# A change to a kernel

A Trainium2 kernel in Tile. Each change is traced through the code before it is run; then its result is given, and at the end why.

## The inputs

From the reference program:

~~~python
D_MODEL = 1024
BATCH = 1
SEQ = 512
DEPTH = 2
GRID_W = 64
N_MIXERS = 2
NA_HEADS = 16
NA_HEAD_DIM = D_MODEL // NA_HEADS
NA_ROWS_MAX = 8
NA_KW = 16
NA_QB = 16
NA_KC = NA_QB + NA_KW
NEG_INF = -1e30
RW_HEAD = 64
RW_HEADS = D_MODEL // RW_HEAD
RW_DECAY_LORA = max(32, int(round(1.8 * D_MODEL ** 0.5 / 32)) * 32)
RW_ICLR_LORA = max(32, int(round(1.8 * D_MODEL ** 0.5 / 32)) * 32)
RW_GATE_LORA = max(32, int(round(0.6 * D_MODEL ** 0.8 / 32)) * 32)
RW_GN_EPS = 64e-5
D_FF = 2816
LN_EPS = 1e-5
DN_ALPHA = (2 * DEPTH) ** 0.25
DN_BETA = (8 * DEPTH) ** -0.25
kernel_name = "hybrid_natten_rwkv7_macaron_deepnorm"
_drawn_inputs = setup_inputs
def setup_inputs(seed: int = 0) -> dict:
    key = jax.random.key(seed)
    ks = iter(jax.random.split(key, 32))
    D, F = D_MODEL, D_FF
    n_a = (DEPTH + 1) // 2
    n_b = DEPTH // 2
    nrm = lambda shape, s: jax.random.normal(next(ks), shape, jnp.float32) * s
    return {
        'x': nrm((BATCH, SEQ, D), 1.0),
        'ffn_w_in': nrm((DEPTH, 2, D, 2 * F), D ** -0.5),
        'ffn_w_out': nrm((DEPTH, 2, F, D), F ** -0.5 * DN_BETA),
        'ln_g': 1.0 + nrm((DEPTH, 3, D), 0.02),
        'ln_b': nrm((DEPTH, 3, D), 0.02),
        'na_w_qkv': nrm((n_a, D, 3 * D), D ** -0.5),
        'na_b_qkv': nrm((n_a, 3 * D), 0.02),
        'na_rpb': nrm((n_a, NA_HEADS, 2 * NA_ROWS_MAX - 1, 2 * NA_KW - 1), 0.02),
        'na_w_o': nrm((n_a, D, D), D ** -0.5 * DN_BETA),
        'na_b_o': nrm((n_a, D), 0.02),
        'rw_mix': jax.random.uniform(next(ks), (n_b, 6, D), jnp.float32),
        'rw_w_rkv': nrm((n_b, 3, D, D), D ** -0.5),
        'rw_w0': jax.random.uniform(next(ks), (n_b, 2, D), jnp.float32, -6.0, 0.0),
        'rw_w1': nrm((n_b, 2, D, RW_DECAY_LORA), D ** -0.5),
        'rw_w2': nrm((n_b, 2, RW_DECAY_LORA, D), 0.5 * RW_DECAY_LORA ** -0.5),
        'rw_a0': nrm((n_b, 2, D), 0.1),
        'rw_a1': nrm((n_b, 2, D, RW_ICLR_LORA), D ** -0.5),
        'rw_a2': nrm((n_b, 2, RW_ICLR_LORA, D), 0.5 * RW_ICLR_LORA ** -0.5),
        'rw_g1': nrm((n_b, D, RW_GATE_LORA), D ** -0.5),
        'rw_g2': nrm((n_b, RW_GATE_LORA, D), RW_GATE_LORA ** -0.5),
        'rw_k_k': 0.85 + nrm((n_b, D), 0.02),
        'rw_k_a': 1.0 + nrm((n_b, D), 0.02),
        'rw_r_k': nrm((n_b, RW_HEADS, RW_HEAD), 0.1),
        'rw_lnx_g': 1.0 + nrm((n_b, D), 0.02),
        'rw_lnx_b': nrm((n_b, D), 0.02),
        'rw_w_out': nrm((n_b, D, D), D ** -0.5 * DN_BETA),
    }
def setup_inputs(seed=0):
    import zlib
    import numpy as np
    out = dict(_drawn_inputs(seed))
    spreads = {}
    factors = {'na_b_qkv': 6.971,
     'na_rpb': 33.338,
     'na_b_o': 3.519,
     'rw_w1': 8.0,
     'rw_w2': 8.0,
     'rw_a0': 7.185,
     'rw_k_k': 64.0,
     'rw_k_a': 8.0,
     'rw_lnx_g': 28.653,
     'rw_lnx_b': 27.211}
    for name, (base, spread) in spreads.items():
        noise = np.random.default_rng([zlib.crc32(name.encode()), seed]).standard_normal(out[name].shape)
        drawn = base * np.exp(spread * noise) if base else spread * noise
        out[name] = __import__('jax').numpy.asarray(drawn.astype(out[name].dtype))
    for name, factor in factors.items():
        out[name] = (out[name] * factor).astype(out[name].dtype)
    return out
~~~

## The kernel

This version passes the check below. Parts that the changes do not touch are left out, as marked.

~~~python
import math
from contextlib import ExitStack, contextmanager
import numpy as np
import concourse.bass as bass
import concourse.tile as tile
from concourse import mybir
from concourse.masks import make_identity
F32 = mybir.dt.float32
BF16 = mybir.dt.bfloat16
F32R = mybir.dt.float32r
I32 = mybir.dt.int32
AF = mybir.ActivationFunctionType
ALU = mybir.AluOpType
AX = mybir.AxisListType
P = 128
D = 1024
S = 512
FF = 2816
NF = FF // P
ND = D // P
NT = S // P
ROWS = 8
GW = 64
QB = 16
KW = 16
NB = GW // QB
HEADS = 16
HD = 64
ALPHA = 4 ** 0.25
LN_EPS = 1e-5
NEG = -1e30
C_LNG, C_LNB, C_BQ, C_BK = 0, 6, 12, 13
C_MIX, C_A0, C_KK, C_KA, C_RK, C_XG, C_XB = 14, 20, 22, 23, 24, 25, 26
C_A0H, C_NKK, C_KKH, C_KA1, C_KA2 = 27, 29, 30, 31, 32
NCOLS, NCOLS_ALL = 27, 33
CH = 64
NC = S // CH
NU = 2 * NC
RING = 11
LEAD = 4
NBUF = 10
MANUAL = {mybir.EngineType.PE}
# ... lines 43 to 48 stand in the diff
HALF = (A, B)
def chunks(ap):
    return ap.rearrange("p (c t) -> p c t", t=CH)
def halves_of(ap):
    return ap.rearrange("p (h t) -> p h t", h=2)
def flat2(ap):
    return ap[:, :D], ap[:, D:]
def flat(ap):
    return ap.rearrange("p a b -> p (a b)")
class Trunk:
    def __init__(self, ctx, tc):
        self.tc = tc
        self.nc = tc.nc
        nc = self.nc
        self.const = ctx.enter_context(tc.tile_pool(name="const", bufs=1))
        self.ident = self.const.tile([P, P], F32, name="ident")
        make_identity(nc, self.ident)
        self.eps = self.const.tile([P, 1], F32, name="eps")
        nc.gpsimd.memset(self.eps, LN_EPS)
    @contextmanager
    def activations(self):
        with self.pool("sb") as self.sb:
            yield
    def ring(self, dtype=F32R):
        return self.sb.tile([P, 2 * D], dtype, name="ring", tag="ring", bufs=RING)
    def new_xT(self):
        return XT([self.sb.tile([P, 4 * D], F32R, name="xT", tag="xT", bufs=2) for _ in range(2)])
    def load_x(self, src):
        self.x = [self.sb.tile([P, D], F32, name=f"x{t}", tag="x", bufs=NT) for t in range(NT)]
        for t in range(NT):
            self.nc.sync.dma_start(self.x[t], src(t))
    def store_x(self, dst):
        for t in range(NT):
            self.nc.sync.dma_start(dst(t), self.x[t])
    def load_cols_params(self, cols):
        nc = self.nc
        self.cols = self.const.tile([P, NCOLS_ALL, ND], F32, name="cols")
        nc.sync.dma_start(self.cols[:, :NCOLS, :], cols)
        for dst, src, n, mul, add in ((C_A0H, C_A0, 2, 0.5, 0.0), (C_NKK, C_KK, 1, -1.0, 0.0), (C_KKH, C_KK, 1, 0.5, 0.0),
                                      (C_KA1, C_KA, 1, 0.5, 0.0), (C_KA2, C_KA, 1, -0.5, 1.0)):
            nc.vector.tensor_scalar(self.cols[:, dst : dst + n, :], self.cols[:, src : src + n, :], mul, add, ALU.mult, ALU.add)
    def col(self, i, c):
        return self.cols[:, i, c : c + 1]
    @contextmanager
    def psum(self, **banks):
        with self.tc.tile_pool(name="ps", bufs=1, space=bass.MemoryType.PSUM) as self.ps:
            self.banks = banks
            yield
    @contextmanager
    def weights(self, n, raw=2):
        with self.pool("w") as self.sb_w:
            self.nw, self.nraw = n, raw
            yield
    def pool(self, name):
# ... lines 103 to 116 stand in the diff
    def rsqrt(self, out, v, t, scale, eps):
        nc = self.nc
        nc.vector.tensor_scalar(v, v, scale, eps, ALU.mult, ALU.add)
        nc.vector.tensor_scalar(out.bitcast(I32), v.bitcast(I32), -0.5, 1597463007.0, ALU.mult, ALU.add)
        for _ in range(3):
            nc.vector.scalar_tensor_tensor(t, out, -0.5, out, ALU.mult, ALU.mult)
            nc.vector.tensor_tensor(t, t, v, ALU.mult)
            nc.vector.scalar_tensor_tensor(out, t, 1.5, out, ALU.add, ALU.mult)
    def tmp(self):
        return self.sb.tile([P, S], F32, name="tmp", tag="tmp", bufs=4)
    def load_cols(self, w, c0, ring=False):
        return self.load_unit(w[:, c0 : c0 + P].rearrange("(c p) f -> p c f", p=P), ND, ring)
    def load_rows(self, w, r0, c0=0, ring=False):
        return self.load_unit(w[r0 : r0 + P, c0 : c0 + D], None, ring)
    def split(self, h, l, raw, eng=None):
        self.nc.scalar.activation(h, raw, AF.Copy)
        (eng or self.nc.vector).tensor_tensor(l, raw, h.bitcast(F32), ALU.subtract)
# ... lines 134 to 138 left out
    def proj(self, u, pp, xT, half=None):
        for c in range(ND):
            cs = slice(c * P, (c + 1) * P)
            out = halves_of(pp) if half is None else halves_of(pp)[:, half]
            self.mm3(out, u[:, 0, cs], u[:, 1, cs], *xT.get(c, half), c == 0, c == ND - 1)
        return pp
    def proj_cols(self, u, xT):
        return self.proj(u, self.bank(), xT)
    def lead(self, cols, xT):
        us = [self.load_cols(w, c0, True) for w, c0 in cols]
        self.led = us, [self.bank() for _ in us], xT
        for i in range(2):
            for u, pp in list(zip(*self.led[:2]))[i * LEAD // 2 : (i + 1) * LEAD // 2]:
                self.proj(u, pp, xT, 0)
            yield
    def follow(self):
        us, pps, xT = self.led
# ... lines 156 to 158 left out
    def acc_rows(self, acc, u, lhs, ts, first, last):
        nc = self.nc
        for t in ts:
            ah, al = lhs(t)
# ... lines 163 to 166 left out
    def token_major(self, load, lhs, n, done, lag=LEAD, lead=None):
        acc = {(t, h): self.bank() for t in range(NT) for h in range(2)}
        units = {}
# ... lines 170 to 178 left out
        parts = self.lead(*lead) if lead else None
# ... lines 180 to 187 left out
    def ln_params(self, i):
        return (self.bcast(self.ln_g[i // 3, i % 3], self.sb, "gbc"),
                self.bcast(self.ln_b[i // 3, i % 3], self.sb, "bbc"))
# ... lines 191 to 196 left out
    def residual_norm(self, params, xT, scale=ALPHA):
        nc = self.nc
        gbc, bbc = params
        banks = []
        def done(t, acc):
            y = self.x[t]
            if xT is not None and not banks:
                banks.extend((self.bank(), self.bank()) for _ in range(NT))
            s0, s1, mu, va, rs = self.small("st", 5)
            hs = [slice(h * 512, (h + 1) * 512) for h in range(2)]
            for h, sm in zip(range(2), (s0, s1)):
                nc.vector.scalar_tensor_tensor(y[:, hs[h]], y[:, hs[h]], scale, acc[h], ALU.mult, ALU.add, accum_out=sm)
            nc.vector.tensor_scalar(mu, s0, s1, -1.0 / D, ALU.add, ALU.mult)
            nc.scalar.activation(self.tmp().bitcast(BF16), y, AF.Square, bias=mu, accum_out=va)
            nc.scalar.activation(rs, va, AF.Sqrt, scale=1.0 / D, bias=self.eps)
            yn = [self.tmp() for _ in range(2)]
            for h in range(2):
                nc.vector.scalar_tensor_tensor(yn[h], y[:, hs[h]], mu, gbc[:, hs[h]], ALU.add, ALU.mult)
            nc.vector.reciprocal(rs, rs)
            for h in range(2):
                nc.vector.scalar_tensor_tensor(y[:, hs[h]], yn[h], rs, bbc[:, hs[h]], ALU.mult, ALU.add)
            if xT is not None:
                self.to_channels(t, y, xT, banks[t])
        return done
# ... lines 221 to 224 left out
    def ffn_lead(w_in):
        return [(w_in, FF * i + f * P) for f in range(LEAD // 2) for i in range(2)]
    def ffn(self, xT, w_in, w_out, ln, nxt, lead=None):
        nc = self.nc
        a = [self.ring().rearrange("p (i c s) -> p i c s", i=2, c=2) for _ in range(NF // 2)]
        for f in range(NF):
# ... lines 231 to 238 left out
            raw = self.tmp()
            nc.vector.scalar_tensor_tensor(raw, pu, 0.5, s, ALU.mult, ALU.mult)
            self.split(h, l, raw)
        params = self.ln_params(ln)
        nxt = nxt()
# ... lines 244 to 251 left out
    def attention(self, xT, w_qkv, b_qkv, bias, mask, w_o, b_o, ln, lead):
        nc = self.nc
        pairs = HEADS // 2
        with self.pool("na") as pool:
# ... lines 256 to 266 left out
            def add_bias(t, acc):
                for h in range(2):
                    hs = slice(h * 512, (h + 1) * 512)
# ... lines 270 to 276 left out
            oT = XT([self.ring() for _ in range(4)])
            na.v = ((v[0], v[1]), (v2[0], v2[1]), (v2[1], v2[2]), (v[2], v[3]))
            for hp in range(-1, pairs + 1):
# ... lines 280 to 294 left out
                if hp == pairs // 2:
                    boc = self.raw()
                    nc.sync.dma_start(boc, b_o.rearrange("(o d) -> o d", o=1).broadcast_to([P, D]))
                    for x in self.x:
                        nc.vector.scalar_tensor_tensor(x, x, ALPHA, boc, ALU.mult, ALU.add)
            params = self.ln_params(ln)
            nxt = self.new_xT()
            self.token_major(
                lambda k, ring: self.load_rows(w_o, k * P, ring=ring),
                oT.tokens, ND,
                self.residual_norm(params, nxt, scale=1.0), lead=(lead, nxt))
        return nxt
    def rwkv_project(self, dram, xraw, w_rkv, w1, w2, a1, g1, g2, heads):
        nc = self.nc
        with self.pool("rwa") as pool:
            k_units = [self.load_rows(w_rkv[1], c * P, ring=True) for c in range(LEAD)]
            quarters = lambda: self.ring(F32).rearrange("p (c s) -> p c s", c=4)
            xx = [q[:, c, :] for q in (quarters(), quarters()) for c in range(4)]
            mixes = [self.new_xT(), XT([self.ring() for _ in range(4)])]
            evs, ev = quarters(), [0]
            wh, gh = ([x.rearrange("p (i s) -> p i s", i=2) for x in flat2(self.ring())] for _ in range(2))
            mixes.append(XT([self.sb.tile([P, D], F32R, name="xm", tag="x", bufs=NT) for _ in range(NT)]
                            + [x for _ in range(2) for x in flat2(self.ring())]))
            def evac():
                ev[0] += 1
                return evs[:, ev[0] % 4, :]
            def mixed(i):
                m = mixes.pop(0)
                mixes.append(m)
                for c in range(ND):
                    if i == 2:
                        (nc.gpsimd if c else nc.vector).tensor_tensor(xx[c], xraw[:, c, 0:S], xraw[:, c, 2 : S + 2], ALU.add)
                        nc.vector.scalar_tensor_tensor(xx[c], xx[c], 0.5, xraw[:, c, 1 : S + 1], ALU.mult, ALU.subtract)
                    raw = self.tmp()
                    nc.vector.scalar_tensor_tensor(raw, xx[c], self.col(C_MIX + i, c),
                                                   xraw[:, c, 1 : S + 1], ALU.mult, ALU.add)
                    self.split(*m.get(c), halves_of(raw))
                return m
            def store(dst, src):
# ... lines 334 to 342 stand in the diff
                u = k_units[c] if c < LEAD else self.load_rows(w_rkv[1], c * P)
# ... lines 344 to 349 stand in the diff
                store(dram["rkv"][1][:, o, :], acc[o])
                sq = self.tmp()
                nc.scalar.activation(sq, acc[o], AF.Square, scale=self.col(C_KK, o))
                if o == 0:
                    ss = self.bank()[:HEADS]
                nc.tensor.matmul(ss, heads_t[:, o, :], sq, start=o == 0, stop=o == ND - 1)
            iv = evac()[:HEADS]
# ... lines 357 to 367 stand in the diff
            for z in range(2):
                raw = self.tmp()[: CH + 1]
# ... lines 370 to 377 stand in the diff
                    for h in range(2):
                        pp = self.bank()
                        ws = slice(h * 512, h * 512 + 512)
                        ts = slice(t * P, t * P + P)
                        self.mm3(pp, *(wh[z][: CH + 1, i, ts] for i in range(2)), *(u[: CH + 1, i, ws] for i in range(2)), True, True)
                        th = evac()
# ... lines 384 to 391 stand in the diff
            nc.sync.dma_start(raw, g1[:, P:].rearrange("(c p) f -> p c f", p=P))
            self.split(u2[:, 0], u2[:, 1], raw)
            pg = [self.proj_cols(u, mg), self.bank()]
            for c in range(ND):
                self.mm3(halves_of(pg[1][:32, :]), u2[:, 0, c, :], u2[:, 1, c, :], *mg.get(c), c == 0, c == ND - 1)
            gn = (P, 32)
            for i, n in enumerate(gn):
                raw = self.tmp()[:n]
# ... lines 400 to 406 stand in the diff
                for i, n in enumerate(gn):
# ... lines 408 to 430 stand in the diff
    def __init__(self, k, pool, bias):
        self.k, self.nc, self.pool, self.bias = k, k.nc, pool, bias
        self.slots = [k.ring().rearrange("p (i h s) -> p i h s", i=2, h=2) for _ in range(2)]
        self.qk, self.den, self.sc = {}, {}, {}
    def tile(self, name, shape, bufs, dtype=F32):
        return self.pool.tile(shape, dtype, name=name, tag=name, bufs=bufs)
    def queries_keys(self, hp, pps):
        k, nc = self.k, self.nc
        qk = self.qk[hp] = self.slots[hp % 2]
        for i, pp in enumerate(pps):
            col = k.col((C_BQ, C_BK)[i], hp)
            nc.scalar.activation(qk[:, i, 0, :], pp, AF.Identity, bias=col)
            nc.vector.scalar_tensor_tensor(qk[:, i, 1, :], pp, col, qk[:, i, 0, :].bitcast(F32), ALU.add, ALU.subtract)
    def softmax(self, hp, hh):
# ... lines 445 to 447 left out
        rows = HALF[hh]
        bt = k.tmp()[:, : 48 * ROWS]
        nc.sync.dma_start(bt, self.bias[2 * hp + hh])
        nc.scalar.activation(bt, bt, AF.Copy, scale=HD ** 0.5)
        bm = self.tile("bm", [P, 3, 256], 2)
        for i, m0 in enumerate((16, 8, 0)):
            nc.gpsimd.tensor_tensor(bm[:, i, :], bt[:, m0 * ROWS : m0 * ROWS + 256], self.msk[:, i, :], ALU.add)
        sc = self.sc[hp, hh] = self.scores[(2 * hp + hh) % len(self.scores)].rearrange("p (b j) -> p b j", b=NB)
        mx = self.tile("mx", [P, 2, NB], 2)
        for b in range(NB):
            if b % 2 == 0:
                pb = k.bank()
            out = pb[:, (b % 2) * 256 : (b % 2) * 256 + 256]
            q = [qk[rows, 0, i, b * P : (b + 1) * P] for i in range(2)]
            kk = [qk[rows, 1, i, self.kt0[b] : self.kt0[b] + 256] for i in range(2)]
# ... lines 463 to 466 left out
        for b in range(NB):
            nc.scalar.activation(sc[:, b, :], sc[:, b, :], AF.Exp, bias=mx[:, 1, b : b + 1], scale=HD ** -0.5,
                                 accum_out=self.den[hp][:, b, hh : hh + 1])
    def transposes(self, hp, hh):
        k, nc = self.k, self.nc
        if hh == 0:
            self.po = k.bank()
        sc = self.sc.pop((hp, hh))
        self.pt = []
        for b2 in range(2):
            pt = self.tile("pt", [P, 2, 256], 2)
            pb = k.bank()
# ... lines 479 to 482 left out
            nc.scalar.activation(flat(pt), pb, AF.Copy)
            self.pt.append(pt)
    def values(self, hp, hh):
        nc = self.nc
        hs = slice((2 * hp + hh) * HD, (2 * hp + hh + 1) * HD)
        for b in range(NB):
            for c in range(2):
                nc.tensor.matmul(self.po[:, b * P + hh * 64 : b * P + hh * 64 + 64],
                                 self.pt[b // 2][:, b % 2, c * P : (c + 1) * P], self.v[b][c][:, hs], start=c == 0, stop=c == 1)
    def outputs(self, hp, oT):
        k, nc = self.k, self.nc
        rec = self.tile("rec", [P, NB, 2], 2)
        nc.vector.reciprocal(rec, self.den[hp])
        on = k.tmp().rearrange("p (g d) -> p g d", d=HD)
        nc.vector.tensor_tensor(on, self.po.rearrange("p (g d) -> p g d", d=HD),
                                rec.rearrange("p b (h o) -> p (b h) o", o=1).broadcast_to([P, NB * 2, HD]), ALU.mult)
        pb = k.bank()
        for b in range(NB):
# ... lines 501 to 530 stand in the diff
        i = self.free.pop(0)
        self.taken.setdefault((hp, q), []).append(i)
        self.st[hp].units.append(self.units[i])
# ... lines 534 to 541 stand in the diff
            list(self.gate(HEADS // 2 - 1))
    def slot(self, n):
        if n >= 1:
            self.finish(n - 1)
        if self.has(n + 1):
            self.invert(n + 1)
        if self.has(n + 2):
            wv = self.st[n + 2].wv = self.tile("wv", [P, ND, P])
            self.nc.sync.dma_start(wv, self.w_v[:, (n + 2) * P : (n + 3) * P].rearrange("(c p) f -> p c f", p=P))
# ... lines 551 to 557 stand in the diff
            work = (t for name in part for t in [next(g[name], None)] if t)
            if self.has(n):
                due = 0.0
                for s in range(4 * half, 4 * half + 4):
                    for room in self.step(n, s):
                        due += room
                        while due > 0:
                            due -= next(work, 100.0)
            for _ in work:
                pass
    @staticmethod
    def has(hp):
        return 0 <= hp < HEADS // 2
    def load(self, hp):
        k, nc, tile_ = self.k, self.nc, self.tile
        p = self.st[hp] = Pair()
        p.k, p.iv = (tile_(n, [P, S], b) for n, b in (("k", 2), ("iv", 1)))
        nc.sync.dma_start(p.k, self.dram["rkv"][1][:, hp, :])
        for h in range(2):
            nc.sync.dma_start(p.iv[HALF[h]], self.dram["iv"][2 * hp + h : 2 * hp + h + 1, :].broadcast_to([CH, S]))
        raw = tile_("a2r", [P, 2, P])
        nc.sync.dma_start(raw, self.a2[:, :, hp * P : (hp + 1) * P])
        p.a2u = self.pool.tile([P, 2, 2, P], F32R, name="a2u", tag="a2u", bufs=1)
        k.split(p.a2u[:, 0], p.a2u[:, 1], raw)
        p.pc = tile_("pc", [CH, NC, 2, 2], 4)
        p.qd = tile_("qd", [P, NU, 32], 2)
        p.qc = tile_("qc", [P, NU, 32], 2)
        p.units, p.ar, p.bk, p.pe = [], [], [], []
    def front(self, hp, z):
        k, nc, tile_ = self.k, self.nc, self.tile
        p = self.st[hp]
        way = slice(None, None, -1) if z else slice(None)
        if z == 0:
            p.r = tile_("r", [P, S])
# ... lines 592 to 603 left out
        e2 = tile_("e2", [P, S], 2)
        nc.scalar.activation(e2, pi, AF.Exp, scale=-1.0)
        th = tile_("th", [P, S], 2)
        nc.scalar.activation(th, pa, AF.Tanh, scale=0.5, bias=k.col(C_A0H + z, hp))
        ar = tile_("ar", [P, NC, 2, CH], 2)
        bk = tile_("bk", [P, NC, 2, CH], 2)
# ... lines 610 to 612 left out
        if z == 0:
            a1, a0, k1, k0, e1 = at[:, :, 1:], at[:, :, 0:1], kc[:, :, 1:], kc[:, :, 0:1], ec[:, :, : CH - 1]
        else:
            a1, a0, k1, k0, e1 = at[:, :, : 0 : -1], at[:, :, 0:1], kc[:, :, : CH - 1], kc[:, :, CH - 1 :], ec[:, :, 1:]
# ... lines 617 to 625 left out
        nc.scalar.activation(kz, th, AF.Identity, scale=k.col(C_KA1, hp), bias=k.col(C_KA2, hp))
# ... lines 627 to 637 left out
    def grams(self, hp, z):
        k, nc = self.k, self.nc
        p = self.st[hp]
        ar, bk = p.ar[z], p.bk[z]
        for q in range(2):
            x, az, _ = self.take(hp, z, q)
            ss, us = slice(q * 4, q * 4 + 4), slice(z * NC + q * 4, z * NC + q * 4 + 4)
            for h in range(2):
                hs = HALF[h]
# ... lines 647 to 650 left out
                src = pg.rearrange("p (u a t) -> p u a t", u=4, a=2)
                mask = self.mask[:, z].rearrange("p (o a) t -> p o a t", o=1)
# ... lines 653 to 662 left out
    def tails(self, hp, z):
        k, nc = self.k, self.nc
        p = self.st[hp]
        for q in range(2):
            for h in range(2):
                hs = HALF[h]
# ... lines 669 to 673 left out
    def values(self, hp):
# ... lines 675 to 686 left out
    def bonus(self, hp):
# ... lines 688 to 690 left out
        pr = k.bank("a")
        nc.tensor.matmul(pr, self.onesb, p.kz, start=True, stop=True)
# ... lines 693 to 695 left out
    def turn(self, hp):
        k, nc, tile_ = self.k, self.nc, self.tile
        p = self.st[hp]
        p.vt = tile_("vt", [P, NC, 2, 2, CH], 2)
# ... lines 700 to 727 left out
    def merge(self, hp):
# ... lines 729 to 731 left out
        for i, (_, az, _) in enumerate(p.units):
# ... lines 733 to 748 left out
        for i, (_, az, _) in enumerate(p.units):
# ... lines 750 to 752 left out
    def step(self, hp, s):
        k, nc, tile_ = self.k, self.nc, self.tile
        p = self.st[hp]
        vt = p.vt
        if s == 0:
            self.py[hp] = k.bank("y").rearrange("p (h t i) -> p h t i", h=2, t=NT)
        zh = [(z, h) for z in range(2) for h in range(2)]
        x, az, tb = zip(*(p.units[2 * z + s // 4] for z in range(2)))
        last = s == NC - 1
        pw = k.bank("c").rearrange("p (n z h i) -> p n z h i", n=2, z=2, h=2)
        tok = (s, NC - 1 - s)
        yo = {(z, h): self.py[hp][HALF[tok[z] % 2], h, tok[z] // 2] for z, h in zh}
        for z, h in zh:
            nc.tensor.matmul(pw[B, 0, z, h], x[z][:, h, s % 4, 0, :], vt[:, s, z, h], start=True, stop=True)
        mw = tile_("mw", [P, 2, 2, CH], 2)
        m, wr = mw[A], mw[B]
        nc.scalar.activation(wr, pw[B, 0], AF.Copy)
        if not last and s:
            pcb = p.pc[:, s].rearrange("p z (h o) -> p z h o", o=1).broadcast_to([CH, 2, 2, CH])
            nc.vector.tensor_tensor(m, vt[A, s], pcb, ALU.mult)
        for z, h in zh:
            nc.tensor.matmul(yo[z, h], x[z][:, h, s % 4, 1, :], vt[:, s, z, h], start=s + h == 0, stop=False)
        yield ROOM[0]
        for z, h in zh:
            nc.tensor.matmul(pw[A, 0, z, h], az[z][B, h, s % 4, :], wr[:, z, h], start=True, stop=True)
        nc.scalar.activation(vt[A, s], pw[A, 0], AF.Copy)
        yield ROOM[1]
        if not last:
            for z, h in zh:
                nc.tensor.matmul(pw[A, 1, z, h], tb[z][:, h, s % 4, :], vt[:, s, z, h], start=True, stop=True)
            if s:
                nc.vector.tensor_tensor(vt[A, s + 1], pw[A, 1], m, ALU.add)
            else:
                nc.vector.tensor_copy(vt[A, s + 1], pw[A, 1])
# ... lines 787 to 792 stand in the diff
        nc.scalar.activation(y, self.py.pop(hp).rearrange("p h t i -> p t h i"), AF.Copy)
        sm = tile_("sm", [P, 4, NT, 2], 2)
        def over(i):
            return sm[:, i].rearrange("p t (h o) -> p t h o", o=1).broadcast_to([P, NT, 2, CH])
        nc.vector.tensor_reduce(sm[:, 0], y, AX.X, ALU.add)
        nc.vector.tensor_scalar(sm[:, 0], sm[:, 0], 1.0 / HD, None, ALU.mult)
        nc.vector.tensor_tensor(y, y, over(0), ALU.subtract)
        y2 = tile_("yh", [P, NT, 2, CH])
        nc.scalar.activation(y2, y, AF.Square)
        nc.vector.tensor_reduce(sm[:, 1], y2, AX.X, ALU.add)
        k.rsqrt(sm[:, 2], sm[:, 1], sm[:, 3], 1.0 / HD, GN_EPS)
        nc.vector.tensor_tensor(y, y, over(2), ALU.mult)
    def gate(self, hp):
        k, nc = self.k, self.nc
        p = self.st.pop(hp)
        bon = p.bon
        g = self.tile("yh", [P, S])
        nc.sync.dma_start(g, self.dram["g"][:, hp, :])
        pt = k.bank("p")
        for t in range(NT):
            nc.tensor.transpose(pt[:, t * P : (t + 1) * P], flat(p.y[:, t]), k.ident)
        nc.vector.scalar_tensor_tensor(bon, pt, k.col(C_XG, hp), bon, ALU.mult, ALU.add)
        nc.vector.scalar_tensor_tensor(bon, bon, k.col(C_XB, hp), g, ALU.add, ALU.mult)
        nc.sync.dma_start(self.dram["o"][:, hp, :], bon)
        yield 0.43
class Pair:
    pass
class XT:
    def __init__(self, tiles):
        self.n = ND // len(tiles)
        self.s = [t.rearrange("p (i h c s) -> p i h c s", i=2, h=2, c=self.n) for t in tiles]
    def get(self, c, half=None):
        return tuple(self.s[c // self.n][:, i, :, c % self.n] if half is None else self.s[c // self.n][:, i, half, c % self.n]
                     for i in range(2))
    def tokens(self, c, t):
        return tuple(self.s[c // self.n][:, i, t // 2, c % self.n, t % 2 * P : (t % 2 + 1) * P] for i in range(2))
    def put(self, k, q, t, src):
        h, l = (self.s[q][:, j, t // 2, :, t % 2 * P : (t % 2 + 1) * P] for j in range(2))
        k.split(h, l, src.rearrange("p (n t) -> p n t", n=4))
class XRaw:
    def __init__(self, k, pool):
        self.x = pool.tile([P, ND, S + 2], F32, name="xraw")
        k.nc.vector.memset(self.x[:, :, 0:1], 0.0)
        k.nc.vector.memset(self.x[:, :, S + 1 : S + 2], 0.0)
    def put(self, k, q, t, src):
        for n in range(4):
            dst = self.x[:, 4 * q + n, 1 : S + 1].rearrange("p (r c) -> p r c", r=ROWS)[:, :, t * QB : (t + 1) * QB]
            src_n = src[:, n * P : (n + 1) * P].rearrange("p (c r) -> p r c", r=ROWS)
            if q:
                k.nc.vector.tensor_copy(dst, src_n)
            else:
                k.nc.scalar.activation(dst, src_n, AF.Copy)
def trunk_kernel(tc, x, ffn_w_in, ffn_w_out, ln_g, ln_b, cols, w_qkv, b_qkv, bias, mask, w_o, b_o,
                 w_rkv, w1, w2, a1, a2, g1, g2, rw_out, heads, tri, smask, onesb, eye, out):
    nc = tc.nc
    with ExitStack() as ctx:
        k = Trunk(ctx, tc)
        k.ln_g, k.ln_b = ln_g, ln_b
        k.load_cols_params(cols)
# ... lines 852 to 858 stand in the diff
        with k.activations(), k.psum(bank=8), k.weights(3):
            k.load_x(grid(x))
            xT = k.new_xT()
            for t in range(NT):
                k.to_channels(t, k.x[t], xT, (k.bank(), k.bank()))
            list(k.lead(k.ffn_lead(ffn_w_in[0, 0]), xT))
            xT = k.ffn(xT, ffn_w_in[0, 0], ffn_w_out[0, 0], 0, k.new_xT, k.attention_lead(w_qkv))
            xT = k.attention(xT, w_qkv, b_qkv, bias, mask, w_o, b_o, 1, k.ffn_lead(ffn_w_in[0, 1]))
            xT = k.ffn(xT, ffn_w_in[0, 1], ffn_w_out[0, 1], 2, k.new_xT, k.ffn_lead(ffn_w_in[1, 0]))
            with k.pool("xr") as xp:
                xraw = XRaw(k, xp)
                k.ffn(xT, ffn_w_in[1, 0], ffn_w_out[1, 0], 3, lambda: xraw)
# ... lines 871 to 880 stand in the diff
    q = np.arange(P)
    m, kr = np.arange(48), np.arange(ROWS)
    dr = np.broadcast_to(kr[None, None, :] - (q % ROWS)[:, None, None] + ROWS - 1, (P, 48, ROWS))
    dc = np.broadcast_to(m[None, :, None] - (q // ROWS)[:, None, None] - 1 + 16, (P, 48, ROWS))
    pad = np.pad(rpb, ((0, 0), (0, 0), (16, 17)))
    return np.ascontiguousarray(pad[:, dr, dc].reshape(HEADS, P, 48 * ROWS))
def window_mask():
    q = np.arange(P) // ROWS
    j = np.arange(256) // ROWS
    out = np.zeros((P, 3, 256), np.float32)
    for i, b in enumerate((0, 1, 3)):
        start = np.clip(b * QB + q - KW // 2, 0, GW - KW)[:, None]
        col = np.clip(b * QB - KW // 2, 0, GW - QB - KW) + j[None, :]
        out[:, i] = np.where((col >= start) & (col < start + KW), 0.0, NEG)
    return out
def scan_constants():
    p, t = np.arange(P)[:, None], np.arange(P)[None, :]
    same = p // CH == t // CH
    tri = np.stack([same & (p <= t), same & (p >= t)], 1)
    s, t = p % CH, np.arange(CH)[None, :]
    mask = np.stack([np.stack([s < t, m], 1) for m in (s <= t, s <= CH - 1 - t)], 1)
    eye = np.arange(32)[None, :, None] == 2 * np.arange(16)[None, None, :] + (np.arange(P) % 2)[:, None, None]
    heads = np.arange(HEADS)[None, None, :] == 2 * np.arange(ND)[None, :, None] + (np.arange(P) // CH)[:, None, None]
    f = lambda a: np.ascontiguousarray(a, dtype=np.float32)
    return dict(heads=f(heads), tri=f(tri), smask=f(mask), onesb=f(same), eye=f(eye))
def arrange(i):
    c = np.ascontiguousarray
    i = {n: np.asarray(a) for n, a in i.items()}
    vectors = [*i["ln_g"].reshape(-1, D), *i["ln_b"].reshape(-1, D), i["na_b_qkv"][0, :D], i["na_b_qkv"][0, D : 2 * D],
               *i["rw_mix"][0], *i["rw_a0"][0], i["rw_k_k"][0], i["rw_k_a"][0], i["rw_r_k"][0].reshape(-1),
               i["rw_lnx_g"][0], i["rw_lnx_b"][0]]
    a = dict(
        x=c(i["x"][0]), ffn_w_in=i["ffn_w_in"], ffn_w_out=i["ffn_w_out"], ln_g=i["ln_g"], ln_b=i["ln_b"],
        cols=c(np.stack([v.reshape(ND, P).T for v in vectors], 1)),
# ... lines 915 to 918 left out
        a1=c(i["rw_a1"][0].transpose(1, 0, 2).reshape(D, 2 * CH)), a2=c(np.stack([np.pad(i["rw_a2"][0][z], ((z * CH, CH - z * CH), (0, 0))) for z in range(2)], 1)),
        g1=i["rw_g1"][0], g2=i["rw_g2"][0], rw_out=i["rw_w_out"][0], **scan_constants())
    return {n: c(v) for n, v in a.items()}
def kernel(**inputs):
# ... lines 923 to 926 left out
    for name, a in arrange(inputs).items():
        arrays[f"in_{name}_dram"] = a
        args.append(nc.dram_tensor(f"in_{name}_dram", a.shape, mybir.dt.from_np(a.dtype), kind="ExternalInput").ap())
    args.append(nc.dram_tensor("out_0_dram", (1, S, D), F32, kind="ExternalOutput").ap())
# ... lines 931 to 934 left out
~~~

## The check

Each version is built for the chip and then run in the instruction-level simulator with its race detector on. The run must end, and the outputs must be finite and agree with the reference within bounds. A version can fail by a data race, a semaphore race, a deadlock, NaN or inf, wrong values, a read of memory that it has not written, or a refusal by the build. The simulator fills memory that was never written with NaN and refuses most reads of bytes that still belong to an earlier tile. Tile gives a tile its slot at its first write; tiles of one tag take their slots in the order in which the code first writes them, while other ready work may be reordered; a deadlock over slots is found when the kernel is built.

## Change 1, to the kernel above

~~~diff
--- before.py
+++ after.py
@@ -43,6 +43,14 @@
 ROOM = (0.8, 1.1, 1.0)
 ORDER = ("front1 front1 values values grams0 grams0 grams0 grams0 values values values values tails0 tails0 tails0 tails0",
          "grams1 grams1 gate grams1 grams1 turn values turn values tails1 tails1 tails1 tails1 front0 merge front0 bonus merge")
+WR_FIRST = (1, 4, 6, 7)
+EDGE = {-2: ("front1 front1 r r r r grams0 r grams0 r grams0 r grams0 r grams1 r grams1 r grams1 r grams1",
+             "values values values values values values values values r r tails0 tails0 tails0 tails0 r r front0 front0 r r r r tails1 tails1 tails1 tails1 bonus"),
+        -1: ("front1 front1 r r r r values values values values grams0 grams0 grams0 grams0 values values values values tails0 tails0 tails0 tails0",
+             "grams1 grams1 grams1 grams1 turn turn tails1 tails1 tails1 tails1 front0 merge front0 bonus merge"),
+        6: ("o o o o o gate" + 9 * " o", "o turn o turn" + 10 * " o" + " merge merge"),
+        7: ("o o o o gate" + 8 * " o", 20 * " o")}
+EARLY = 5
 DECAY = math.exp(-0.5)
 GN_EPS = 64e-5
 A, B = slice(0, 64), slice(64, 128)
@@ -103,14 +111,14 @@
         return self.tc.tile_pool(name=name, bufs=1)
     def bank(self, tag="bank"):
         return self.ps.tile([P, 512], F32, name=tag, tag=tag, bufs=self.banks.get(tag))
-    def load_unit(self, src, chunks=None, ring=False):
+    def load_unit(self, src, chunks=None, ring=False, eng=None):
         rows = P if chunks else src.shape[0]
         raw = self.raw()
         u = self.ring() if ring else self.sb_w.tile([P, 2 * D], F32R, name="w", tag="w", bufs=self.nw)
         u = u.rearrange("p (i f) -> p i f", i=2)
         dst = raw[:rows] if chunks is None else raw.rearrange("p (c f) -> p c f", c=chunks)
         self.nc.sync.dma_start(dst, src)
-        self.split(u[:rows, 0, :], u[:rows, 1, :], raw[:rows], self.nc.gpsimd)
+        self.split(u[:rows, 0, :], u[:rows, 1, :], raw[:rows], eng or self.nc.gpsimd)
         return u
     def raw(self):
         return self.sb_w.tile([P, 1024], F32, name="raw", tag="raw", bufs=self.nraw)
@@ -334,9 +342,14 @@
                 t = evac()
                 nc.scalar.activation(t, src, AF.Copy)
                 nc.sync.dma_start(dst, t)
-            def rkv(i, m, cs):
-                for c in cs:
-                    store(dram["rkv"][i][:, c, :], self.proj_cols(self.load_cols(w_rkv[i], c * P), m))
+            def raws(i, dst):
+                for c in range(ND):
+                    t = self.tmp()
+                    nc.vector.scalar_tensor_tensor(t, xx[c], self.col(C_MIX + i, c), xraw[:, c, 1 : S + 1], ALU.mult, ALU.add)
+                    nc.sync.dma_start(dst[:, c, :], t)
+                    yield c, t
+            wr = self.raw().rearrange("p (c f) -> p c f", c=ND)
+            nc.sync.dma_start(wr, w_rkv[0][:, :P].rearrange("(c p) f -> p c f", p=P))
             mk, mw = mixed(2), mixed(1)
             acc = [self.bank() for _ in range(ND)]
             for c in range(ND):
@@ -344,6 +357,8 @@
                 for o in range(ND):
                     self.mm3(halves_of(acc[o]), u[:, 0, o * P : (o + 1) * P], u[:, 1, o * P : (o + 1) * P],
                              *mk.get(c), c == 0, c == ND - 1)
+            ma = mixed(4)
+            list(raws(3, dram["xv"]))
             heads_t = self.tmp()[:, : ND * HEADS].rearrange("p (c h) -> p c h", c=ND)
             nc.sync.dma_start(heads_t, heads)
             for o in range(ND):
@@ -357,11 +372,6 @@
             nc.vector.tensor_scalar(iv, ss, 1e-24, None, ALU.max)
             nc.vector.reciprocal(iv, iv)
             nc.sync.dma_start(dram["iv"], iv)
-            for c in range(ND):
-                t = self.tmp()
-                nc.vector.scalar_tensor_tensor(t, xx[c], self.col(C_MIX + 3, c), xraw[:, c, 1 : S + 1], ALU.mult, ALU.add)
-                nc.sync.dma_start(dram["xv"][:, c, :], t)
-            mr = mixed(0)
             pw = self.proj_cols(self.load_cols(w1, 0), mw)
             wt = evac()
             nc.scalar.activation(wt, pw, AF.Tanh)
@@ -370,8 +380,12 @@
                 nc.sync.dma_start(raw[0:CH], wt[z * CH : (z + 1) * CH])
                 nc.vector.memset(raw[CH:], 1.0)
                 self.split(wh[z][: CH + 1, 0, :], wh[z][: CH + 1, 1, :], raw)
-            rkv(0, mr, range(2))
-            ma = mixed(4)
+            pr = self.bank()
+            for c, t in raws(0, dram["xr"]):
+                nc.tensor.matmul(pr, wr[:, c, :], t, start=c == 0, stop=c == ND - 1)
+            store(dram["rkv"][0][:, 0, :], pr)
+            store(dram["ah"], self.proj_cols(self.load_cols(a1, 0), ma))
+            mg = mixed(5)
             for z in range(2):
                 u = self.load_unit(w2[z])
                 for t in range(NT):
@@ -384,8 +398,6 @@
                         nc.scalar.activation(th, pp, AF.Tanh, scale=0.5)
                         nc.vector.tensor_scalar(th, th, -0.5 * DECAY, -0.5 * DECAY, ALU.mult, ALU.add)
                         nc.sync.dma_start(dram["lw"][:, z, t, ws], th)
-            mg = mixed(5)
-            store(dram["ah"], self.proj_cols(self.load_cols(a1, 0), ma))
             u = self.load_cols(g1, 0)
             u2 = pool.tile([P, 2, ND, 32], F32R, name="g1b")
             raw = self.tmp()[:, : ND * 32].rearrange("p (c f) -> p c f", c=ND)
@@ -400,7 +412,6 @@
                 nc.scalar.activation(raw, pg[i][:n], AF.Tanh, scale=0.5)
                 nc.vector.tensor_scalar(raw, raw, 0.5, 0.5, ALU.mult, ALU.add)
                 self.split(gh[i][:n, 0, :], gh[i][:n, 1, :], raw)
-            rkv(0, mr, range(2, 4))
             ug = [self.load_rows(g2, 0), self.load_unit(g2[P:, :])]
             for c in range(ND):
                 pp = self.bank()
@@ -408,23 +419,25 @@
                     cs = slice(c * P, c * P + P)
                     self.mm3(pp, ug[i][:n, 0, cs], ug[i][:n, 1, cs], gh[i][:n, 0, :], gh[i][:n, 1, :], i == 0, i == 1)
                 store(dram["g"][:, c, :], pp)
-            rkv(0, mr, range(4, ND))
-    def rwkv_scan(self, dram, consts, a2, w_v):
+    def rwkv_scan(self, dram, consts, a2, w_r, w_v, w_out):
         with self.pool("rwb") as pool:
-            scan = Scan(self, pool, dram, consts, a2, w_v)
+            scan = Scan(self, pool, dram, consts, a2, w_r, w_v, w_out)
             scan.run()
-    def rwkv_out(self, o, w_out, ln, lead):
-        params = self.ln_params(ln)
+    def rwkv_out(self, x, o, w_out, ln, lead):
         oT = self.new_xT()
-        for c in range(ND):
+        units = []
+        for c in range(EARLY, ND):
             raw = self.tmp()
             self.nc.sync.dma_start(raw, o[:, c, :])
             self.split(*oT.get(c), halves_of(raw))
+            units.append(self.load_unit(w_out[c * P : (c + 1) * P, :], None, True, self.nc.vector))
+        self.load_x(x)
+        params = self.ln_params(ln)
         nxt = self.new_xT()
         self.token_major(
-            lambda k, ring: self.load_rows(w_out, k * P, ring=ring),
-            oT.tokens, ND,
-            self.residual_norm(params, nxt), lead=(lead, nxt))
+            lambda k, ring: units[k],
+            lambda k, t: oT.tokens(EARLY + k, t), ND - EARLY,
+            self.residual_norm(params, nxt, scale=1.0), 1, lead=(lead, nxt))
         return nxt
 class Heads:
     kt0 = (0, 64, 192, 256)
@@ -501,30 +514,60 @@
             nc.tensor.transpose(pb[:, b * P : (b + 1) * P], flat(on[:, 2 * b : 2 * b + 2, :]), k.ident)
         k.split(*oT.get(hp), halves_of(pb))
 class Scan:
-    def __init__(self, k, pool, dram, consts, a2, w_v):
-        self.k, self.nc, self.pool, self.dram, self.a2, self.w_v = k, k.nc, pool, dram, a2, w_v
+    def __init__(self, k, pool, dram, consts, a2, w_r, w_v, w_out):
+        self.k, self.nc, self.pool, self.dram, self.a2, self.w_r, self.w_v, self.w_out = k, k.nc, pool, dram, a2, w_r, w_v, w_out
         nc = self.nc
         self.tri = pool.tile([P, 2, P], F32, name="tri")
         self.mask = pool.tile([P, 2, 2, CH], F32, name="mask")
         self.onesb = pool.tile([P, P], F32, name="onesb")
         self.eye = consts["eye"]
-        for n in ("tri", "mask", "onesb"):
-            nc.sync.dma_start(getattr(self, n), consts[n])
-        raw = self.tile("e", [P, S], 2)
-        nc.sync.dma_start(raw, dram["ah"])
         self.ah = pool.tile([P, 2, S], F32R, name="ah")
-        k.split(self.ah[:, 0, :], self.ah[:, 1, :], raw)
         self.xv = pool.tile([P, ND, S], F32, name="xv")
-        for c in range(ND):
-            nc.sync.dma_start(self.xv[:, c, :], dram["xv"][:, c, :])
+        self.consts = consts
         self.units = [(pool.tile([P, 2, 4, 2, CH], F32, name=f"xs{i}"), pool.tile([P, 2, 4, CH], F32, name=f"az{i}"),
                        pool.tile([P, 2, 4, CH], F32, name=f"tb{i}")) for i in range(NBUF)]
-        for _, az, _ in self.units:
-            nc.gpsimd.memset(az[96:P, :, :, 0:32], 0.0)
+        self.clear(self.units[:-2])
         self.free = list(range(NBUF))
         self.taken, self.st, self.py = {}, {}, {}
     def tile(self, tag, shape, bufs=1):
         return self.pool.tile(shape, F32, name=tag, tag=tag, bufs=bufs)
+    def clear(self, units):
+        for _, az, _ in units:
+            self.nc.gpsimd.memset(az[96:P, :, :, 0:32], 0.0)
+    def receptances(self):
+        nc = self.nc
+        one = lambda ap: ap.rearrange("p a b c d -> p (a b c d)")
+        two = lambda ap: ap.rearrange("p a b c -> p (a b c)")
+        xr = [h for x, az, tb in self.units[-2:] for h in (one(x)[:, :S], one(x)[:, S:], two(az), two(tb))]
+        for c in range(ND):
+            nc.sync.dma_start(xr[c], self.dram["xr"][:, c, :])
+        w = {}
+        def load(hp, ap):
+            w[hp] = ap.rearrange("p (c f) -> p c f", c=ND)
+            nc.sync.dma_start(w[hp], self.w_r[:, hp * P : (hp + 1) * P].rearrange("(c p) f -> p c f", p=P))
+        for hp, i in zip(WR_FIRST, (4, 5, 6, 7)):
+            load(hp, one(self.units[i][0]))
+            if hp == 1:
+                for c in range(ND):
+                    nc.sync.dma_start(self.xv[:, c, :], self.dram["xv"][:, c, :])
+        rest = [hp for hp in range(1, ND) if hp not in WR_FIRST]
+        while rest:
+            pair, rest = rest[:2], rest[2:]
+            vt = self.tile("vt", [P, NC, 2, 2, CH], 2)
+            for i, hp in enumerate(pair):
+                load(hp, one(vt)[:, i * D : (i + 1) * D])
+        for hp in WR_FIRST + tuple(hp for hp in range(1, ND) if hp not in WR_FIRST):
+            pr = self.k.bank("y")
+            for c in range(ND):
+                nc.tensor.matmul(pr, w[hp][:, c, :], xr[c], start=c == 0, stop=c == ND - 1)
+                if c % 2 and c < ND - 1:
+                    yield 1.7
+            if hp == ND - 1:
+                self.clear(self.units[-2:])
+            t = self.tile(("yh", "yt")[hp % 2], [P, S])
+            nc.scalar.activation(t, pr, AF.Copy)
+            nc.sync.dma_start(self.dram["rkv"][0][:, hp, :], t)
+            yield 1.7
     def take(self, hp, z, q):
         if q == 0:
             self.free += self.taken.pop((hp - 2, 0) if z else (hp - 3, 1), [])
@@ -534,8 +577,15 @@
         return self.units[i]
     def run(self):
         with self.k.tc.manual_schedule(engines=MANUAL):
+            raw = self.tile("e", [P, S], 2)
+            for dst, src in ((raw, self.dram["ah"]), (self.tri, self.consts["tri"])):
+                self.nc.sync.dma_start(dst, src)
             self.load(0)
+            self.k.split(self.ah[:, 0, :], self.ah[:, 1, :], raw)
             list(self.front(0, 0))
+            for n in ("mask", "onesb"):
+                self.nc.sync.dma_start(getattr(self, n), self.consts[n])
+            self.rs, self.out = self.receptances(), self.outs()
             for n in range(-2, HEADS // 2):
                 self.slot(n)
             self.finish(HEADS // 2 - 1)
@@ -551,7 +601,8 @@
         g = {name: self.has(m) and getattr(self, name.rstrip("012"))(m, *a) or iter(()) for name, m, *a in (
             ("front1", n + 2, 1), ("front0", n + 3, 0), ("grams0", n + 2, 0), ("grams1", n + 2, 1), ("tails0", n + 2, 0),
             ("tails1", n + 2, 1), ("values", n + 2), ("gate", n - 1), ("bonus", n + 2), ("turn", n + 1), ("merge", n + 1))}
-        parts = [ORDER[0].split(), ORDER[1].split()]
+        g["r"], g["o"] = self.rs, self.out
+        parts = [part.split() for part in EDGE.get(n, ORDER)]
         for half, part in enumerate(parts):
             if half and self.has(n + 3):
                 self.load(n + 3)
@@ -787,6 +838,30 @@
         for z, h in zh:
             nc.tensor.matmul(yo[z, h], az[z][A, h, s % 4, :], vt[A, s, z, h], start=False, stop=last and h == 1)
         yield ROOM[2]
+    def outs(self):
+        nc = self.nc
+        rows = lambda ap, k: ap[k * P : (k + 1) * P, :]
+        w = [self.tile(n, [P, NC, 2, CH], 2).rearrange("p a b c -> p (a b c)") for n in ("ar", "ar", "bk", "bk")]
+        w += [self.tile("wv", [P, ND, P]).rearrange("p a b -> p (a b)"),
+              self.units[self.taken[5, 1][0]][0].rearrange("p a b c d -> p (a b c d)")]
+        for i in range(EARLY - 1):
+            nc.sync.dma_start(self.xv[:, i, :], self.dram["o"][:, i, :])
+            nc.sync.dma_start(w[i], rows(self.w_out, i))
+        for n, (t, h) in enumerate((t, h) for t in range(NT) for h in range(2)):
+            hs = slice(h * 512, (h + 1) * 512)
+            x = self.tile(("e", "e2", "th")[n % 3], [P, S], 2)
+            nc.sync.dma_start(x, rows(self.dram["x"], t)[:, hs])
+            acc = self.k.bank("ag"[n % 2])
+            for i in range(EARLY):
+                if n == 0 and i == EARLY - 1:
+                    nc.sync.dma_start(self.xv[:, i, :], self.dram["o"][:, i, :])
+                    nc.sync.dma_start(w[i], rows(self.w_out, i))
+                nc.tensor.matmul(acc, self.xv[:, i, t * P : (t + 1) * P], w[i][:, hs], start=i == 0, stop=i == EARLY - 1)
+                if i < EARLY - 1:
+                    yield 0.86
+            nc.vector.scalar_tensor_tensor(x, x, ALPHA, acc, ALU.mult, ALU.add)
+            nc.sync.dma_start(rows(self.dram["x"], t)[:, hs], x)
+            yield 0.86
     def finish(self, hp):
         k, nc, tile_ = self.k, self.nc, self.tile
         y = self.st[hp].y = tile_("yt", [P, NT, 2, CH])
@@ -852,7 +927,7 @@
         dp = ctx.enter_context(tc.tile_pool(name="dram", bufs=1, space=bass.MemoryType.DRAM))
         def dt(name, shape):
             return dp.tile(shape, F32, name=name)
-        dram = dict(rkv=[dt(f"d_{n}", [P, ND, S]) for n in "rkv"], xv=dt("d_xv", [P, ND, S]), g=dt("d_g", [P, ND, S]), o=dt("d_o", [P, ND, S]),
+        dram = dict(rkv=[dt(f"d_{n}", [P, ND, S]) for n in "rkv"], xr=dt("d_xr", [P, ND, S]), xv=dt("d_xv", [P, ND, S]), g=dt("d_g", [P, ND, S]), o=dt("d_o", [P, ND, S]),
                     ah=dt("d_ah", [P, S]), lw=dt("d_lw", [P, 2, NT, D]), iv=dt("d_iv", [HEADS, S]), x=dt("d_x", [S, D]))
         grid = lambda ap: lambda t: ap.rearrange("(r c) d -> c r d", r=ROWS)[t * QB : (t + 1) * QB]
         rows = lambda ap: lambda t: ap[t * P : (t + 1) * P, :]
@@ -871,10 +946,9 @@
                 k.store_x(grid(dram["x"]))
                 k.rwkv_project(dram, xraw.x, w_rkv, w1, w2, a1, g1, g2, heads)
         with k.psum(a=2, g=2, p=1, c=1, y=2):
-            k.rwkv_scan(dram, dict(tri=tri, mask=smask, onesb=onesb, eye=eye), a2, w_rkv[2])
+            k.rwkv_scan(dram, dict(tri=tri, mask=smask, onesb=onesb, eye=eye), a2, w_rkv[0], w_rkv[2], rw_out)
         with k.activations(), k.psum(bank=8), k.weights(3):
-            k.load_x(rows(dram["x"]))
-            xT = k.rwkv_out(dram["o"], rw_out, 4, k.ffn_lead(ffn_w_in[1, 1]))
+            xT = k.rwkv_out(rows(dram["x"]), dram["o"], rw_out, 4, k.ffn_lead(ffn_w_in[1, 1]))
             k.ffn(xT, ffn_w_in[1, 1], ffn_w_out[1, 1], 5, lambda: None)
             k.store_x(rows(out[0]))
 def bias_grid(rpb):
~~~

### Trace

1. The diff, in order.
- `WR_FIRST`, `EDGE`, `EARLY`: the first two and last two slots get their own order strings, with the new names `r` and `o`.
- `load_unit(..., eng=None)`: selects the engine for the low-half subtraction.
- `rwkv_project`: `rkv` goes. `raws` writes `dram["xv"]` and `dram["xr"]`. `wr` holds a `raw` buffer. Only chunk 0 of `dram["rkv"][0]` is stored. `mixed(4)` and `mixed(5)` move.
- `rwkv_out`: output chunks 5 to 7 only, `scale=1.0`, lag 1, `load_x` inside.
- `Scan.__init__` and `run`: loads move, and `clear` covers units 0 to 7.
- `receptances`: units 4 to 9, `vt`, PSUM tag `y`, tags `yh`/`yt`, `rkv[0]` chunks 1 to 7.
- `slot`: `g["r"]`, `g["o"]`, `EDGE.get`.
- `outs`: `xv`, tags `ar`, `bk`, `wv`, `e`, `e2`, `th`, one unit, PSUM tags `a` and `g`, `dram["x"]`.
- `trunk_kernel`: `d_xr` and new arguments.

2. Mixing buffers. `mixes` has three entries. `mixed(2)` takes the first, `mixed(1)` the second, `mixed(4)` the third, `mixed(5)` the first again. `mk` is last read by the `acc` loop, which stands earlier. `mw` is read by the `w1` projection and is not overwritten. `ma` is read by the `a1` projection. `xx` is filled in `mixed(2)`, before both calls of `raws`. This closes.

3. `wr` in `rwkv_project`. It holds one of two `raw` slots until the eight matmuls into `pr`; the units loaded meanwhile need one raw at a time and can use the other slot. `wr` is [P, 8, 128] F32 and `t` is [P, 512] F32, so `pr` is one 2 KiB bank, and the start and stop flags are at c = 0 and 7. Each `t` comes from `tmp` with four slots and is read by its matmul right after the yield. Legal.

4. Who writes the receptances now? Formerly `rkv(0, mr, ...)` wrote all 8 chunks. Now `store(dram["rkv"][0][:, 0, :], pr)` writes chunk 0, and chunks 1 to 7 depend on the generator `self.rs`.
Yields per head pair: `if c % 2 and c < ND - 1: yield 1.7` fires at c = 1, 3, 5, and one more yield follows the DMA. That is 4 per pair. The order is `WR_FIRST`, then 2, 3, 5, thus 1, 4, 6, 7, 2, 3, 5: 7 pairs, 28 yields. The store of pair number j of that list is emitted in the call number 4j.

5. How many calls are made? The line `for t in [next(g[name], None)]` makes one call per name in the string.
- `EDGE[-2][0]`: four `r`, four after the `grams0` items, three between the `grams1` items: 11.
- `EDGE[-2][1]`: `r r`, `r r`, `r r r r`: 8. Total 19.
- `EDGE[-1][0]`: `r r r r`: 4. Total 23.
- `EDGE[-1][1]`: none. `EDGE[6]`, `EDGE[7]` and `ORDER` have none.
Does anything drain the remainder? `for _ in work: pass` drains only the generator made from the part's names. `run` drains with `list` only `front(0, 0)` and `gate`. Nothing else touches `self.rs`. So the count stays at 23 of 28.

6. State after call 23. Pair 1 is stored at call 4, pair 4 at 8, 6 at 12, 7 at 16, 2 at 20. Calls 21 to 23 emit the matmuls of pair 3 for c = 0 to 5. Calls 24 and 28, which would store pairs 3 and 5, never happen. `dram["rkv"][0][:, 3, :]` and `[:, 5, :]` have no writer anywhere.

7. When are they read? `("front0", n + 3, 0)` gives front0 of pair 1 at n = -2, in the second half, after call 4; pair 2 at n = -1, after call 20; pair 3 at n = 0. `front` allocates `p.r = tile_("r", [P, S])` at z = 0; its load is on a line left out, but the stored receptances have no other printed consumer and `has(3)` is true, so chunk 3 is read. The memory was never written, so the simulator's fill of NaN comes in. If nothing stops the run at the read itself, it reaches `ar` and then `po`/`py` matmuls of pair 3, and the output through `gate`.

8. Second question: does `clear` damage anything? `xr` lies in units 8 and 9, with `xr[2]` and `xr[6]` in their `az`. `if hp == ND - 1: self.clear(self.units[-2:])` runs after pair 7, the fourth of the list. Pair 2 still reads `xr[2]` and `xr[6]`, and pair 3 `xr[2]`, now zero in partitions 96 to 127 for the first 32 of each 64 tokens. So 64 of 1024 channels are lost for half the tokens: pair 2 has a finite error of about a quarter. A real fault on every schedule, but finite.

9. The other borrowed places. Pair 0 takes units 0 to 3; grams of pair 1 take 4 to 7 at n = -1, after call 23, while the weights in units 4 to 7 are last read at call 16. Unit 8 is first taken by pair 2 at n = 0, after the last emitted read of `xr`. `vt` of `turn(0)` comes in the second half of n = -1, after the last emitted read of `w[3]`. The abandoned `y` bank has only matmuls on it, so it is released and causes no slot cycle.

10. `outs`. 8 groups of 5 yields is 40. The `o` items are 14 + 12 in slot 6 and 12 + 20 in slot 7, together 58, so it completes. Its body starts in slot 6, when `gate(4)` has run in slot 5; chunks 0 to 4 of `dram["o"]` are written. `taken` is keyed `(hp, q)`; `taken[5, 1]` would be freed only by a pair 8, and its units are last read in steps 4 to 7 of slot 5. `xv` is last read by `values(7)` in slot 5. Whether `turn` or `merge` of pair 7 still reads `ar` or `bk` stands on lines left out.

11. `rwkv_out`. Chunks 5 to 7 with `oT.tokens(EARLY + k, t)` and `units[k]` agree; `dram["x"]` already holds ALPHA·x plus the first five chunks, so `scale=1.0` is right. `load_x` follows the stores to the same DRAM tile, and Tile orders them.

12. Weighing. Two faults hold on every schedule. The early clear gives finite errors. The five missing `r` items leave receptances 3 and 5 unwritten, which brings NaN at the read of chunk 3 in slot 0 and hides the finite error. The forecast is NaN on the way; a refusal of the unwritten read itself is the nearest alternative, and plain wrong values come after it.

Verdict before the run: it produces NaN or inf (chance of passing: 3 in 100).

### Result

The version produced NaN or inf.

~~~text
NonfiniteError: d_r_74 has 65536 nan elements, 100%
~~~

## Trying a fix

Step 6 found this fault: with 23 of 28 calls emitted, chunks 3 and 5 of `dram["rkv"][0]` have no writer. `d_r_74` is that tile, and 65536 elements at 100% are 128 × 512, one whole chunk. Step 8's early clear is mended as well.

~~~diff
--- before.py
+++ after.py
@@ -44,8 +44,8 @@
 ORDER = ("front1 front1 values values grams0 grams0 grams0 grams0 values values values values tails0 tails0 tails0 tails0",
          "grams1 grams1 gate grams1 grams1 turn values turn values tails1 tails1 tails1 tails1 front0 merge front0 bonus merge")
-WR_FIRST = (1, 4, 6, 7)
+WR_FIRST = (1, 4, 5, 6)
 EDGE = {-2: ("front1 front1 r r r r grams0 r grams0 r grams0 r grams0 r grams1 r grams1 r grams1 r grams1",
              "values values values values values values values values r r tails0 tails0 tails0 tails0 r r front0 front0 r r r r tails1 tails1 tails1 tails1 bonus"),
-        -1: ("front1 front1 r r r r values values values values grams0 grams0 grams0 grams0 values values values values tails0 tails0 tails0 tails0",
+        -1: ("front1 front1 r r r r r r r r r values values values values grams0 grams0 grams0 grams0 values values values values tails0 tails0 tails0 tails0",
              "grams1 grams1 grams1 grams1 turn turn tails1 tails1 tails1 tails1 front0 merge front0 bonus merge"),
         6: ("o o o o o gate" + 9 * " o", "o turn o turn" + 10 * " o" + " merge merge"),
~~~

The `r` items now number 11 + 8 + 9 = 28, so all seven chunks are stored, before `turn` of pair 0 takes a `vt` slot and before pair 3's front. The order becomes 1, 4, 5, 6, 2, 3, 7, so `hp == ND - 1` clears units 8 and 9 after their last read. The remaining risk is a second fault in `outs` or on left-out lines that the NaN hid; the printed lifetimes there close. Chance of passing: 87 in 100.

The patched version passed the check.

The pass confirms that 28 calls complete the receptances; no run isolates the new `WR_FIRST`, and the patched version was not run on a chip. The patch cures both faults and keeps the deferral; it changes the pair order and adds five `r` items to the first half of slot -1. `if hp == ND - 1` still depends on 7 being left out of `WR_FIRST` and could test the last pair instead. That the lifetimes in `outs` close rests partly on left-out lines of `turn` and `merge`.

## Why change 1 failed

The rule comes from the code: `next(g[name], None)` advances a generator once per name in the string, and `for _ in work: pass` drains the list of names, not `self.rs`. Before the change, straight-line `rkv(0, mr, ...)` calls stored all the chunks, so no count could fall short. A chip would take whatever bytes the scratch tensor held as receptances, so its results would be wrong (not run).

The trace in hindsight. The right cause was reached. Steps 4 to 6 decided it. One phrase in step 7 is false: "reaches `ar` and then `po`/`py` matmuls"; the message names `d_r_74` itself, so the run ended at the read of that tile, before `ar`; and `self.po` belongs to `Heads`, and the scan has `self.py`. Step 7 also rested on the unprinted load of `p.r`, and step 10 left the last reads of `ar` and `bk` open. The passing run is consistent with step 8's account of the early clear, which the patched version cures by making pair 7 the last, but no failing run isolates that fault. The `outs` buffers raised no objection in the passing run.

To carry over. When a generator that writes data is advanced by names in a schedule string, count its yields against the names, and list which stores fall after the last call. If it clears borrowed memory, compare the clear with the last trip of the actual order rather than the highest index.
